# A change to a kernel

A Trainium2 kernel in raw Bass. Each change is traced through the code before it is run; then its result is given, and at the end why.

## The inputs

From the reference program:

~~~python
D_MODEL = 2048
BATCH = 1
SEQ = 256
DEPTH = 1
CHUNK = 64
EPS = 1e-6
NEG_INF = -1e30
D_MIX = D_MODEL
DIFF_WIDTH = D_MIX // 2
GMLP_WIDTH = D_MIX - DIFF_WIDTH
DIFF_HEADS = 8
DIFF_QK_DIM = DIFF_WIDTH // DIFF_HEADS // 2
DIFF_V_DIM = 2 * DIFF_QK_DIM
ROPE_DIMS = DIFF_QK_DIM // 4
ROPE_THETA = 500000.0
Q_BLOCK = 128
GMLP_GROUPS = 8
GMLP_GROUP_CH = GMLP_WIDTH // GMLP_GROUPS
GMLP_LEN = 128
Q_COLS = DIFF_HEADS * 2 * DIFF_QK_DIM
K_COLS = DIFF_HEADS * 2 * DIFF_QK_DIM
V_COLS = DIFF_HEADS * DIFF_V_DIM
U_COLS = GMLP_WIDTH
Z_COLS = GMLP_WIDTH
IN_COLS = Q_COLS + K_COLS + V_COLS + U_COLS + Z_COLS
PEER_HEADS = 8
PEER_N_KEYS = 128
PEER_N_EXPERTS = PEER_N_KEYS * PEER_N_KEYS
PEER_QUERY_DIM = 256
PEER_HALF = PEER_QUERY_DIM // 2
PEER_TOPK = 16
PEER_TOKEN_BLOCK = 128
kernel_name = "hymba_diffattn_gmlp_peer_block"
_drawn_inputs = setup_inputs
def setup_inputs(seed: int = 0) -> dict:
    key = jax.random.key(seed)
    ks = jax.random.split(key, 20)
    f32 = jnp.float32
    nrm = lambda k, shape, s: jax.random.normal(k, shape, f32) * s
    gain = lambda k, shape: 1.0 + 0.02 * jax.random.normal(k, shape, f32)
    return {
        "x": jax.random.normal(ks[0], (BATCH, SEQ, D_MODEL), f32),
        "mix_norm_g": gain(ks[1], (DEPTH, D_MODEL)),
        "w_in": nrm(ks[2], (DEPTH, D_MODEL, IN_COLS), D_MODEL ** -0.5),
        "lambda_q1": nrm(ks[3], (DEPTH, DIFF_QK_DIM), 0.1),
        "lambda_k1": nrm(ks[4], (DEPTH, DIFF_QK_DIM), 0.1),
        "lambda_q2": nrm(ks[5], (DEPTH, DIFF_QK_DIM), 0.1),
        "lambda_k2": nrm(ks[6], (DEPTH, DIFF_QK_DIM), 0.1),
        "subln_g": gain(ks[7], (DEPTH, DIFF_V_DIM)),
        "gmlp_z_norm_g": gain(ks[8], (DEPTH, GMLP_WIDTH)),
        "gmlp_w_s": nrm(ks[9], (DEPTH, GMLP_GROUPS, GMLP_LEN, GMLP_LEN), GMLP_LEN ** -0.5),
        "gmlp_b_s": gain(ks[10], (DEPTH, GMLP_GROUPS, GMLP_LEN)),
        "gmlp_out_g": gain(ks[11], (DEPTH, GMLP_WIDTH)),
        "w_out": nrm(ks[12], (DEPTH, D_MIX, D_MODEL), D_MIX ** -0.5),
        "ffn_norm_g": gain(ks[13], (DEPTH, D_MODEL)),
        "peer_w_q": nrm(ks[14], (DEPTH, D_MODEL, PEER_HEADS * PEER_QUERY_DIM), D_MODEL ** -0.5),
        "peer_sub_keys": nrm(ks[15], (DEPTH, PEER_HEADS, 2, PEER_N_KEYS, PEER_HALF), PEER_HALF ** -0.5),
        "peer_u": nrm(ks[16], (DEPTH, PEER_N_EXPERTS, D_MODEL), D_MODEL ** -0.5),
        "peer_v": nrm(ks[17], (DEPTH, PEER_N_EXPERTS, D_MODEL), 0.3),
        "final_norm_g": gain(ks[18], (D_MODEL,)),
    }
def setup_inputs(seed=0):
    import zlib
    import numpy as np
    out = dict(_drawn_inputs(seed))
    spreads = {}
    factors = {'lambda_q1': 3.294,
     'lambda_q2': 64.0,
     'subln_g': 12.623,
     'gmlp_z_norm_g': 21.557,
     'gmlp_b_s': 18.962,
     'gmlp_out_g': 10.647,
     'ffn_norm_g': 11.407,
     'final_norm_g': 8.046}
    for name, (base, spread) in spreads.items():
        noise = np.random.default_rng([zlib.crc32(name.encode()), seed]).standard_normal(out[name].shape)
        drawn = base * np.exp(spread * noise) if base else spread * noise
        out[name] = __import__('jax').numpy.asarray(drawn.astype(out[name].dtype))
    for name, factor in factors.items():
        out[name] = (out[name] * factor).astype(out[name].dtype)
    return out
~~~

## The kernel

This version passes the check below. Parts that the changes do not touch are left out, as marked.

~~~python
import math
import numpy as np
import concourse.bass as bass
from concourse import mybir
from contextlib import ExitStack
FP32 = mybir.dt.float32
FP32R = mybir.dt.float32r
U32 = mybir.dt.uint32
ALU = mybir.AluOpType
ACT = mybir.ActivationFunctionType
AX = mybir.AxisListType
P = 128
T, D = 256, 2048
TT = T // P
KT = D // P
HALF = D // 2
BANK = 512
HEADS, QK, VD = 8, 64, 128
ROT = 8
CHUNK = 64
GROUPS = 8
EPS = 1e-6
LAMBDA_INIT = 0.8 - 0.6 * math.exp(-0.3 * 0)
PH, TOPK, NKEYS = 8, 16, 128
HC = 2 * PH
FLOOR = -3.0e38
NEG = -1e30
UNIT = 1024
N_PROJ, N_OUT, N_WQ, N_U, N_V = 5 * KT, 2 * KT, 2 * HC, 2 * NKEYS, 2 * NKEYS
OUT0 = N_PROJ
WQ0 = OUT0 + N_OUT
U0 = WQ0 + N_WQ
V0 = U0 + N_U
END = V0 + N_V
RAW_SLOTS, HI_SLOTS, LO_SLOTS = 4, 4, 2
VG = 8
N_VG = NKEYS // VG
SPREAD_BANK = [(4 if s < VG // 2 else 0) + s % 2 for s in range(VG)]
Q_, K_, V_, Z_, U_ = range(5)
COLS = {Z_: 4096, U_: 3072, Q_: 0, K_: 1024, V_: 2048}
ATT0 = 3 * KT
COMBOS = TT * HEADS
STARTS = [3 * c // 2 for c in range(COMBOS)]
BESIDE0, BESIDE1 = ATT0, OUT0 + KT // 2
TOKB = 4
N_BATCH = T // TOKB
E2A = NKEYS // 2
PIECES = HC + 2 + PH + 2 * 7 + 1
PICKS_AT = (14, 24)
ROOTS_AT = (21, 27)
BESIDE_CHOICE = 2
GATES_AT = (10, 20)
BANK0 = (0, 4, 0, 4, 4)
PAIRS = NKEYS // 2
SPREAD1 = PAIRS - N_BATCH // 2
SPREAD2 = N_BATCH // VG
def hybrid_peer_block(nc, x, w_in, w_out, wq_t, keys_t, u_t, peer_v, ws_t, bs_t, gain_t, z_gain, out_gain,
                      subln_gain, final_gain, lambdas, rope, out):
    ctx = ExitStack()
    with ctx:
        base = (nc.sbuf_base + 63) // 64 * 64
        def at(name, off, shape, dt=FP32):
            return nc.alloc_sbuf_tensor_at(name, shape, dt, offset=base + off)
        def sem(name):
            return ctx.enter_context(nc.semaphore(name))
        KB = 1024
        store = at("store", 0, [P, NKEYS, T])
        X = at("X", 0, [P, TT, D])
        GRP = at("GRP", 16 * KB, [P, 5, TT, HALF])
        MIX = at("MIX", 56 * KB, [P, TT, D])
        QT = at("QT", 72 * KB, [P, HEADS, T])
        KTr = at("KTr", 80 * KB, [P, HEADS, T])
        PR = at("PR", 88 * KB, [P, 2, 2, T])
        AM = at("AM", 92 * KB, [P, 2, T])
        AT = at("AT", 94 * KB, [P, 2, P])
        XS = at("XS", 72 * KB, [P, TT, D])
        SQ = at("SQ", 96 * KB, [P, HALF])
        JUNK = at("JUNK", 100 * KB, [P, HALF])
        RT = at("RT", 104 * KB, [P, 4, 2 * HEADS, ROT])
        SQX = at("SQX", 88 * KB, [P, TT, D])
        ZG = at("ZG", 110 * KB, [P, HALF])
        OG = at("OG", 114 * KB, [P, HALF])
        WST = at("WST", 118 * KB, [P, GROUPS, P])
        SG = at("SG", 122 * KB, [P, VD])
        LAMV = at("LAMV", 123 * KB, [P, 4, QK])
        ROPE = at("ROPE", 124 * KB, [P, 2, TT, ROT])
        SC = at("SC", 64 * KB, [P, TT, HC, NKEYS])
        QTQ = at("QTQ", 80 * KB, [P, HC, T])
        KEYS = at("KEYS", 96 * KB, [P, HC, NKEYS])
        CAND = at("CAND", 104 * KB, [P, PH, TOPK, TOPK])
        EQ = at("EQ", 112 * KB, [P, PH, TOPK, TOPK])
# ... lines 92 to 94 left out
        BEST = at("BEST", 126 * KB, [P, PH, TOPK])
        CI = at("CI", 126 * KB + 512, [P, PH, TOPK], U32)
        CIA = at("CIA", 127 * KB, [P, PH, TOPK], U32)
        CF = at("CF", 127 * KB + 512, [P, PH, TOPK])
        ROWS = at("ROWS", 62 * KB, [P, 3, PH * TOPK])
        xT = at("xT", 128 * KB, [P, KT, 2, T], FP32R)
        ACC = at("ACC", 128 * KB, [P, TT, D])
        WHL = at("WHL", 144 * KB, [P, VG, 2, T], FP32R)
        FG = at("FG", 0, [P, D])
        FJ = at("FJ", 8 * KB, [P, HALF])
        RAW = at("RAW", 160 * KB, [P, RAW_SLOTS, UNIT])
        HI = at("HI", 176 * KB, [P, HI_SLOTS, UNIT], FP32R)
        LO = at("LO", 192 * KB, [P, LO_SLOTS, UNIT], FP32R)
        off = [200 * KB]
        def small(name, shape, dt=FP32):
            n = 4 * int(np.prod(shape[1:]))
            t = at(name, off[0], shape, dt)
            off[0] += (n + 31) // 32 * 32
            return t
        IDENT = small("IDENT", [P, P])
        IOTA = small("IOTA", [P, NKEYS])
        EG = small("EG", [P, 3, T])
        GT = small("GT", [P, 2, KT])
        BS = small("BS", [P, GROUPS])
        SS = small("SS", [P, 10])
        GS = small("GS", [P, 2, 3, TT, GROUPS])
        LAM = small("LAM", [P, 8])
        NB = small("NB", [P, 2, 2])
        LS = small("LS", [P, 2, 2])
        RL = small("RL", [P, 2, 2])
        GM = small("GM", [P, 3, PH])
        ONE1 = small("ONE1", [P, TOKB, NKEYS])
        ONE2 = small("ONE2", [P, TOKB, E2A])
        PS = ctx.enter_context(nc.psum_tensor("PS", [P, 8, BANK], FP32))
        x1_dram = nc.dram_tensor("x1_spill", [T, D], FP32).ap()
        raw_ready = [sem(f"raw_ready{i}") for i in range(RAW_SLOTS)]
        hi_ready, used = sem("hi_ready"), sem("used")
        lo_ready = [sem(f"lo_ready{i}") for i in range(LO_SLOTS)]
        x_ready, small_ready = [sem(f"x_ready{i}") for i in range(TT)], sem("small_ready")
        gain_ready, row_scales = sem("gain_ready"), sem("row_scales")
        consts = sem("consts")
        dve_chain = sem("dve_chain")
        sums0 = sem("sums0")
        sums = sem("sums")
        means = sem("means")
        roots = sem("roots")
        rows_ready = sem("rows_ready")
# ... lines 142 to 156 left out
        gelus = sem("gelus")
        one1, one2, one2g, g_done, g_read = sem("one1"), sem("one2"), sem("one2g"), sem("g_done"), sem("g_read")
        w_hi, w_lo, flushed = sem("w_hi"), sem("w_lo"), sem("flushed")
        scaled, act_scaled = sem("scaled"), sem("act_scaled")
        fg_ready, fin, stored = sem("fg_ready"), sem("fin"), sem("stored")
        v_view = peer_v.rearrange("(e j) d -> e j d", j=NKEYS)
        N_SMALL = 10
        block = ctx.enter_context(nc.Block())
        @block.sync
        def _(sp):
            def former(slot, count):
                sp.wait_ge(lo_ready[slot % 2], count)
            def load(n, slot, src):
                if n is not None and n >= RAW_SLOTS:
                    former(slot, n // 2 - 1)
                sp.dma_start(RAW[:, slot, :], src).then_inc(raw_ready[slot], 16)
            sp.dma_start(X[:, 1, :], x[P:T, :]).then_inc(x_ready[1], 16)
            for g in range(5):
                for k in range(KT):
                    n = g * KT + k
                    load(n, n % RAW_SLOTS, w_in[k * P:(k + 1) * P, COLS[g]:COLS[g] + UNIT])
            for g in range(2):
                for k in range(KT):
                    n = OUT0 + g * KT + k
                    load(n, n % RAW_SLOTS, w_out[k * P:(k + 1) * P, g * UNIT:(g + 1) * UNIT])
            for u in range(N_WQ):
                load(WQ0 + u, u % RAW_SLOTS, wq_t[u // 2, :, (u % 2) * UNIT:(u % 2 + 1) * UNIT])
            with sp.Fori(0, N_U // 4) as i:
                for r in range(4):
                    former(r, i * 2 + ((U0 + r) // 2 - 1))
                    load(None, r,
                         u_t[bass.ds(i * 2 + r // 2, 1), :, (r % 2) * UNIT:(r % 2 + 1) * UNIT]
                         .rearrange("a p n -> p (a n)"))
            with sp.Fori(0, N_VG) as g:
                for u in range(2 * VG):
                    h, jj = divmod(u, VG)
                    former(u, g * VG + ((V0 + u) // 2 - 1))
                    load(None, u % RAW_SLOTS,
                         v_view[:, bass.ds(g * VG + jj, 1), h * UNIT:(h + 1) * UNIT]
                         .rearrange("p a n -> p (a n)"))
            for tt in range(TT):
                sp.wait_ge(fin, tt + 1)
                sp.dma_start(out[tt * P:(tt + 1) * P, :], ACC[:, tt, :]).then_inc(stored, 16)
            sp.wait_ge(stored, 16 * TT)
        @block.gpsimd
        def _(pool):
            nc.gpsimd.memset(IDENT[:], 0.0).then_inc(consts, 1)
            nc.gpsimd.iota(IOTA[:], [[1, NKEYS]], base=0, channel_multiplier=0,
                           allow_small_or_imprecise_dtypes=True).then_inc(consts, 1)
            pool.wait_ge(consts, 2)
            nc.gpsimd.affine_select(out=IDENT[:], in_=IDENT[:], compare_op=ALU.not_equal, fill=1.0, base=0,
                                    pattern=[[-1, P]], channel_multiplier=1).then_inc(consts, 1)
            pool.dma_start(GT[:], gain_t).then_inc(gain_ready, 16)
            loads = [
                (BS[:], bs_t), (WST[:], ws_t),
                (ZG[:], z_gain.broadcast_to([P, HALF])), (OG[:], out_gain.broadcast_to([P, HALF])),
                (SG[:], subln_gain.broadcast_to([P, VD])),
                (LAMV[:].rearrange("p a b -> p (a b)"), lambdas.broadcast_to([P, 4 * QK])),
                (ROPE[:], rope),
            ]
            for dst, src in loads:
                pool.dma_start(dst, src).then_inc(small_ready, 16)
            pool.wait_ge(small_ready, 16 * len(loads))
            pool.wait_ge(consts, 3)
            nc.gpsimd.memset(WST[CHUNK:P, :, 0:CHUNK], 0.0).then_inc(consts, 1)
            pool.wait_ge(consts, 4)
            for n in range(BESIDE0 + 1, BESIDE1, 2):
                pool.wait_ge(hi_ready, n + 1)
                pool.wait_ge(used, n - (LO_SLOTS - 1))
                nc.gpsimd.tensor_tensor(LO[:, n % 2, :], RAW[:, n % 4, :], HI[:, n % 4, :].bitcast(FP32),
                                        ALU.subtract).then_inc(lo_ready[n % 2], 1)
            pool.wait_ge(tr_lo, 24)
            pool.dma_start(KEYS[:], keys_t).then_inc(keys_ready, 16)
            pool.wait_ge(x1_ready, 8)
            for tt in range(TT):
                pool.dma_start(x1_dram[tt * P:(tt + 1) * P, :], X[:, tt, :]).then_inc(x1_saved, 16)
            with pool.Fori(BESIDE_CHOICE, SPREAD1) as i:
                for r in (1, 3):
                    pool.wait_ge(hi_ready, i * 4 + (U0 + r + 1))
                    pool.wait_ge(used, i * 4 + (U0 + r - (LO_SLOTS - 1)))
                    nc.gpsimd.tensor_tensor(LO[:, r % 2, :], RAW[:, r, :], HI[:, r, :].bitcast(FP32),
                                            ALU.subtract).then_inc(lo_ready[r % 2], 1)
            for of_both in (0, N_BATCH):
                with pool.Fori(0, N_BATCH) as b:
                    pool.wait_ge(one2, b + (of_both + 1))
                    nc.gpsimd.tensor_tensor(ONE2[:], ONE2[:], EG[:, 2, bass.ds(b * TOKB, TOKB)].unsqueeze(2)
                                            .broadcast_to([P, TOKB, E2A]), ALU.mult).then_inc(one2g, 1)
            pool.wait_ge(used, V0 + 16 * 9)
            pool.dma_start(FG[:], final_gain.broadcast_to([P, D])).then_inc(fg_ready, 16)
        @block.scalar
        def _(act):
            def hi_part(slot):
                nc.scalar.activation(HI[:, slot, :], RAW[:, slot, :], ACT.Copy).then_inc(hi_ready, 1)
            def hi(n):
                act.wait_ge(raw_ready[n % 4], 16 * (n // RAW_SLOTS + 1))
                if n >= HI_SLOTS:
                    act.wait_ge(used, n - (HI_SLOTS - 1))
                hi_part(n % 4)
            def hi_at(it, per, u):
                act.wait_ge(raw_ready[u % 4], it * (4 * per) + 16 * (u // 4 + 1))
                act.wait_ge(used, it * per + (u - (HI_SLOTS - 1)))
                hi_part(u % 4)
            n_sums = [0]
            def squares(src, col, junk):
                if n_sums[0]:
                    act.wait_ge(sums, n_sums[0])
                n_sums[0] += 1
                nc.scalar.activation(junk, src, ACT.Square, accum_out=SS[:, col:col + 1]).then_inc(sums, 1)
            def root(count, dst):
                act.wait_ge(means, count)
                nc.scalar.activation(dst, dst, ACT.Sqrt).then_inc(roots, 1)
            def transposed_hi(kp, bank, count, gain):
                act.wait_ge(tr_done, count)
                for k in (2 * kp, 2 * kp + 1):
                    src = PS[:, bank, (k % 2) * T:(k % 2 + 1) * T]
                    if gain is None:
                        ins = nc.scalar.activation(xT[:, k, 0, :], src, ACT.Copy)
                    else:
                        ins = nc.scalar.activation(xT[:, k, 0, :], src, ACT.Copy, scale=GT[:, gain, k:k + 1])
                ins.then_inc(tr_hi, 1)
            act.dma_start(X[:, 0, :], x[0:P, :]).then_inc(x_ready[0], 16)
            act.wait_ge(gain_ready, 16)
            for kp in range(4):
                transposed_hi(kp, 4 + kp, kp + 1, 0)
# ... lines 281 to 285 left out
                transposed_hi(kp, kp, kp + 1, 0)
                hi(kp + 1)
            for tt in range(TT):
                act.wait_ge(x_ready[tt], 16)
                nc.scalar.activation(SQX[:, tt, :], X[:, tt, :], ACT.Square, accum_out=SS[:, tt:tt + 1]).then_inc(sums0, 1)
                hi(9 + tt)
            root(1, SS[:, 6:8])
            def copy_out(g):
                act.wait_ge(row_scales, 1)
                for tt in range(TT):
                    for c in range(2):
                        act.wait_ge(used, KT * (g + 1))
                        nc.scalar.activation(GRP[:, g, tt, c * BANK:(c + 1) * BANK], PS[:, BANK0[g] + 2 * tt + c, :],
                                             ACT.Gelu_apprx_tanh if g == U_ else ACT.Copy,
                                             scale=SS[:, 8 + tt:9 + tt]).then_inc(evac, 1)
            def heads_out(b):
                act.wait_ge(qk_tr, b + 1)
                nc.scalar.activation((QT, KTr)[b // 4][:, 2 * (b % 4):2 * (b % 4) + 2, :],
                                     PS[:, b, :].rearrange("p (a b) -> p a b", a=2), ACT.Copy).then_inc(qk_out, 1)
# ... lines 305 to 321 left out
            def head_out(c):
                tt, h = divmod(c, HEADS)
                act.wait_ge(pv_done, c + 1)
                nc.scalar.activation(MIX[:, tt, h * VD:(h + 1) * VD], PS[:, 3, 0:VD], ACT.Copy).then_inc(pv_out, 1)
# ... lines 326 to 382 left out
            def gelu(pair, count):
                act.wait_ge(tile_out, count)
                part = store[:, bass.ds(pair * 2, 2), :]
                nc.scalar.activation(part, part, ACT.Gelu_apprx_tanh).then_inc(gelus, 1)
            def first_scores_out(tt):
                for b in range(4):
                    act.wait_ge(sc_done, 4 * tt + b + 1)
                    nc.scalar.activation(SC[:, tt, 4 * b:4 * b + 4, :],
                                         PS[:, 4 + b, :].rearrange("p (a b) -> p a b", b=NKEYS), ACT.Copy).then_inc(sc_out, 1)
            def picks_to_rows(tt):
                act.wait_ge(picks_tr, tt + 1)
                nc.scalar.activation(EG[:, :, tt * P:(tt + 1) * P],
                                     PS[:, 7 - tt, 0:3 * P].rearrange("p (a b) -> p a b", b=P), ACT.Copy).then_inc(picks_out, 1)
            def pair_hi(i):
                for r in range(4):
                    hi_at(i, 4, U0 + r)
# ... lines 399 to 412 left out
            def weight_hi(g, s):
                act.wait_ge(used, g * 16 + (V0 - 16 + 9 + s))
                nc.scalar.activation(WHL[:, s, 0, :], store[:, bass.ds(g * VG + s, 1), :].rearrange("p a t -> p (a t)"),
                                     ACT.Copy).then_inc(w_hi, 1)
# ... lines 417 to 426 left out
            def values(g, first=False, late=False, next_late=False):
                for u in range(2 * VG):
                    if not (first and u < 3):
                        hi_at(g, 2 * VG, V0 + u)
                    if late and u == 2:
                        act.wait_ge(g_read, 2 * N_BATCH)
                        for s in range(4):
                            weight_hi(g, s)
                    if late and u == 3:
                        for s in range(4, 8):
                            weight_hi(g, s)
                    if not late and u < 4:
                        weight_hi(g, u + 4)
                    if u >= 12 and not next_late:
                        weight_hi(g + 1, u - 12)
# ... lines 442 to 448 left out
            values(N_VG - 1, next_late=True)
            act.wait_ge(flushed, 8 * N_VG - 4)
            act.wait_ge(fg_ready, 16)
            for tt in range(TT):
                squares(ACC[:, tt, 0:HALF], tt, FJ[:])
            for tt in range(TT):
                act.wait_ge(flushed, 8 * N_VG - 2 + 2 * tt)
                squares(ACC[:, tt, HALF:D], 2 + tt, FJ[:])
            root(7, SS[:, 6:8])
            act.wait_ge(scaled, 1)
            nc.scalar.activation(ACC[:, 1, :], ACC[:, 1, :], ACT.Copy, scale=SS[:, 9:10]).then_inc(act_scaled, 1)
        @block.vector
        def _(dve):
            chain = [0]
            v = nc.vector
            def link(ins):
                chain[0] += 1
                ins.then_inc(dve_chain, 1)
                dve.wait_ge(dve_chain, chain[0])
            def split(u):
                v.tensor_tensor(LO[:, u % 2, :], RAW[:, u % 4, :], HI[:, u % 4, :].bitcast(FP32),
                                ALU.subtract).then_inc(lo_ready[u % 2], 1)
            def lo(n):
                if BESIDE0 <= n < BESIDE1 and n % 2:
                    return
                dve.wait_ge(hi_ready, n + 1)
                if n >= LO_SLOTS:
                    dve.wait_ge(used, n - (LO_SLOTS - 1))
                split(n)
            def lo_at(it, per, u):
                dve.wait_ge(hi_ready, it * per + (u + 1))
                dve.wait_ge(used, it * per + (u - (LO_SLOTS - 1)))
                split(u)
            def mean(dst, src, n):
                v.tensor_scalar(dst, src, 1.0 / n, EPS, ALU.mult, ALU.add).then_inc(means, 1)
            def transposed_lo(kp, bank, count, gain):
                dve.wait_ge(tr_hi, count)
                for k in (2 * kp, 2 * kp + 1):
                    src = PS[:, bank, (k % 2) * T:(k % 2 + 1) * T]
                    hi_part = xT[:, k, 0, :].bitcast(FP32)
                    if gain is None:
                        ins = v.tensor_tensor(xT[:, k, 1, :], src, hi_part, ALU.subtract)
                    else:
                        ins = v.scalar_tensor_tensor(xT[:, k, 1, :], src, GT[:, gain, k:k + 1], hi_part,
                                                     ALU.mult, ALU.subtract)
                ins.then_inc(tr_lo, 1)
            def scale_rows(tt):
                v.tensor_scalar(XS[:, tt, :], X[:, tt, :], SS[:, 8 + tt:9 + tt], None, ALU.mult).then_inc(rows_ready, 1)
            for kp in range(4):
                transposed_lo(kp, 4 + kp, kp + 1, 0)
                if kp < 2:
# ... lines 500 to 511 left out
            def group_sums(rows, which, tt):
                link(v.tensor_tensor(SQ[:], rows, rows, ALU.mult))
                link(v.tensor_reduce(GS[:, which, 0, tt, :], SQ[:].rearrange("p (a b) -> p a b", b=P), AX.X, ALU.add))
            def group_scale(rows, which, tt, gain):
                link(v.reciprocal(GS[:, which, 2, tt, :], GS[:, which, 1, tt, :]))
                by = rows.rearrange("p (a b) -> p a b", b=P)
                link(v.tensor_tensor(by, by, GS[:, which, 2, tt, :].unsqueeze(2).broadcast_to([P, 8, P]), ALU.mult))
                return v.tensor_tensor(by, by, gain, ALU.mult)
# ... lines 520 to 530 left out
            def minus_lambda():
                maps = SQ[:, 0:2 * QK].rearrange("p (a b) -> p a b", a=2)
                link(v.tensor_tensor(maps, LAMV[:, 0:4:2, :], LAMV[:, 1:4:2, :], ALU.mult))
                v.tensor_reduce(LAM[:, 0:2], maps, AX.X, ALU.add).then_inc(lam_sums, 1)
# ... lines 535 to 611 left out
            mean(SS[:, 6:8], SS[:, 0:2], HALF)
            dve.wait_ge(roots, 5)
            link(v.reciprocal(SS[:, 8:10], SS[:, 6:8]))
            lo(OUT0 + 6)
            for tt in range(TT):
                v.scalar_tensor_tensor(MIX[:, tt, HALF:D], MIX[:, tt, HALF:D], SS[:, 8 + tt:9 + tt], OG[:],
                                       ALU.mult, ALU.mult).then_inc(rows_ready, 1)
            for kp in range(4, 8):
                transposed_lo(kp, kp, 8 + kp + 1, None)
            def residual(g, b):
                tt, c = divmod(b, 2)
                cols = slice(g * UNIT + c * BANK, g * UNIT + (c + 1) * BANK)
                v.tensor_tensor(X[:, tt, cols], PS[:, 4 * g + b, :], X[:, tt, cols], ALU.add).then_inc(x1_ready, 1)
            for n in range(OUT0 + 8, WQ0 + 2):
                lo(n)
                if OUT0 + KT + 2 <= n < OUT0 + KT + 6:
                    residual(0, n - OUT0 - KT - 2)
            for b in range(4):
                residual(1, b)
            dve.wait_ge(sums, 6)
            link(v.tensor_tensor(SS[:, 4:6], SS[:, 0:2], SS[:, 2:4], ALU.add))
            mean(SS[:, 6:8], SS[:, 4:6], D)
            dve.wait_ge(roots, 6)
            link(v.reciprocal(SS[:, 8:10], SS[:, 6:8]))
            for tt in range(TT):
                scale_rows(tt)
            for kp in range(KT // 2):
                transposed_lo(kp, kp, 16 + kp + 1, 1)
            def add_halves(dst, bank):
                v.tensor_reduce(dst, PS[:, bank, :].rearrange("p (a t) -> p t a", a=2), AX.X, ALU.add).then_inc(tile_out, 1)
            def query(c):
                dve.wait_ge(used, WQ0 + 2 * c + 2)
                add_halves(QTQ[:, c, :], c % 2)
            for n in range(WQ0 + 2, U0 + 2):
# ... lines 646 to 693 left out
            def score(j, bank, units):
                dve.wait_ge(used, units)
                add_halves(store[:, bass.ds(j, 1), :].rearrange("p a t -> p (a t)"), bank)
# ... lines 697 to 702 left out
            def piece(i):
                tt = 0 if done[0] < PIECES else 1
                if done[tt] < PIECES:
                    next(pieces[tt])
                    done[tt] += 1
# ... lines 708 to 725 left out
            def apply_gates(b, bank, j0, count):
                dve.wait_ge(g_done, count + 1)
                part = store[:, j0:j0 + E2A, bass.ds(b * TOKB, TOKB)]
                v.tensor_tensor(part, part, PS[:, bank, 0:TOKB * E2A]
                                .rearrange("p (t j) -> p j t", t=TOKB), ALU.mult).then_inc(g_read, 1)
            def pair(i, first=False):
                for r in range(4):
                    lo_at(i, 4, U0 + r)
                    b = (i - SPREAD1) * 2 + r // 2
                    if r % 2 == 0:
                        one_hot(ONE2, 1, b, b, 0, one2)
                        one_hot(ONE1, 0, b, b, 0, one1)
                        if first and r == 2:
                            dve.wait_ge(gelus, SPREAD1)
                        if not (first and r == 0):
                            apply_gates(b - 1, 2 + (r // 2 + 1) % 2, 0, b - 1)
                    if r == 1:
                        score(i * 2 - 1, 1, i * 4 + U0)
                    if r == 3:
                        score(i * 2, 0, i * 4 + (U0 + 2))
# ... lines 746 to 748 left out
            def weight_lo(g, s):
                dve.wait_ge(w_hi, g * VG + (s + 1))
                v.tensor_tensor(WHL[:, s, 1, :], store[:, bass.ds(g * VG + s, 1), :].rearrange("p a t -> p (a t)"),
                                WHL[:, s, 0, :].bitcast(FP32), ALU.subtract).then_inc(w_lo, 1)
            def flush(g, h, b, onto_first):
                dve.wait_ge(used, g * 16 + (V0 + 8 * h + 8))
                tt, c = divmod(b, 2)
                cols = slice(h * UNIT + c * BANK, h * UNIT + (c + 1) * BANK)
                if not onto_first:
                    dve.wait_ge(flushed, g * 8 + (4 * h + b - 7))
                v.tensor_tensor(ACC[:, tt, cols], PS[:, 4 * h + b, :], ACC[:, tt, cols], ALU.add).then_inc(flushed, 1)
            def values(g, first=False, second=False, spread=True, late=False, next_late=False):
                for u in range(2 * VG):
                    lo_at(g, 2 * VG, V0 + u)
                    if u % 2 == 0 and (spread or late and u == 0):
                        b = g * VG + u // 2
                        s = (u // 2 - 1) % VG
                        if spread:
                            one_hot(ONE2, 1, b, b + N_BATCH, E2A, one2)
                            one_hot(ONE1, 0, b, b + N_BATCH, 0, one1)
                        if first and u == 0:
                            apply_gates(N_BATCH - 1, 3, 0, N_BATCH - 1)
                        else:
                            if first and u == 2:
                                dve.wait_ge(gelus, PAIRS)
                            apply_gates(b - 1, SPREAD_BANK[s], E2A, b + (N_BATCH - 1))
                    if u == 0 and (first or late):
                        if first:
                            score(NKEYS - 1, 1, V0)
                        for s in range(4):
                            weight_lo(g, s)
                    if u < 4:
                        weight_lo(g, u + 4)
                    if u >= 12 and not next_late:
                        weight_lo(g + 1, u - 12)
                    if u % 2 and u < VG and not first:
                        flush(g - 1, 1, u // 2, second)
                    if u % 2 and u > VG:
                        if first and u == VG + 1:
                            dve.wait_ge(x1_back, 16 * TT)
                        flush(g, 0, u // 2 - 4, first)
# ... lines 790 to 795 left out
            with dve.Fori(SPREAD2 + 1, N_VG - 1) as g:
                values(g, spread=False)
            values(N_VG - 1, spread=False, next_late=True)
            for b in range(4):
                flush(N_VG - 1, 1, b, False)
            dve.wait_ge(sums, 10)
            link(v.tensor_tensor(SS[:, 4:6], SS[:, 0:2], SS[:, 2:4], ALU.add))
            mean(SS[:, 6:8], SS[:, 4:6], D)
            dve.wait_ge(roots, 7)
            v.reciprocal(SS[:, 8:10], SS[:, 6:8]).then_inc(scaled, 1)
            dve.wait_ge(scaled, 1)
            v.scalar_tensor_tensor(ACC[:, 0, :], ACC[:, 0, :], SS[:, 8:9], FG[:], ALU.mult, ALU.mult).then_inc(fin, 1)
            dve.wait_ge(act_scaled, 1)
            v.tensor_tensor(ACC[:, 1, :], ACC[:, 1, :], FG[:], ALU.mult).then_inc(fin, 1)
        @block.tensor
        def _(pe):
            mm = nc.tensor.matmul
            def transpose_tiles(src, tiles, bank, tt):
                for k in tiles:
                    b = bank + (k - tiles[0]) // 2
                    last = nc.tensor.transpose(PS[:, b, (k % 2) * T + tt * P:(k % 2) * T + (tt + 1) * P],
                                               src[:, tt, k * P:(k + 1) * P], IDENT[:])
                    if tt == TT - 1 and k % 2:
                        last.then_inc(tr_done, 1)
            def row_unit(u, bank, high, low, first, last, free=None):
                h, l = HI[:, u % 4, :], LO[:, u % 2, :]
                for tt in range(TT):
                    if free:
                        free(tt)
                    for c in range(2):
                        cols = slice(c * BANK, (c + 1) * BANK)
                        mm(PS[:, bank + 2 * tt + c, :], high(tt), h[:, cols], start=first, stop=False)
                        mm(PS[:, bank + 2 * tt + c, :], high(tt), l[:, cols], start=False, stop=False)
                    for c in range(2):
                        cols = slice(c * BANK, (c + 1) * BANK)
                        ins = mm(PS[:, bank + 2 * tt + c, :], low(tt), h[:, cols], start=False, stop=last)
                ins.then_inc(used, 1)
            def column_unit(u, bank, ready=None):
                for kk in range(KT // 2):
                    k = (KT // 2) * (u % 2) + kk
# ... lines 836 to 842 left out
                    if not kk:
                        ins = mm(PS[:, bank, 0:T], LO[:, u % 2, cols], xT[:, k, 0, :], start=False, stop=False)
                ins.then_inc(used, 1)
            def x_part(k, part):
                return lambda tt: xT[:, k, part, tt * P:(tt + 1) * P]
            def lo_wait(n):
                pe.wait_ge(lo_ready[n % 2], n // 2 + 1)
            pe.wait_ge(consts, 3)
            for tt in range(TT):
                pe.wait_ge(x_ready[tt], 16)
                transpose_tiles(X, range(8), 4, tt)
            def heads_transposed(b):
                g = (Q_, K_)[b // 4]
                pe.wait_ge(roped, 2 * g + 2)
                for h in (2 * (b % 4), 2 * (b % 4) + 1):
                    for tt in range(TT):
                        last = nc.tensor.transpose(PS[:, b, (h % 2) * T + tt * P:(h % 2) * T + (tt + 1) * P],
                                                   GRP[:, g, tt, h * P:(h + 1) * P], IDENT[:])
                last.then_inc(qk_tr, 1)
            def scores(c):
                tt, h = divmod(c, HEADS)
# ... lines 864 to 887 left out
            for g in range(5):
                for k in range(KT):
# ... lines 890 to 895 left out
                    if k == 0 and g in (V_, U_):
                        pe.wait_ge(evac, 4 * (g - 1))
                        if g == U_:
                            def free(tt):
                                pe.wait_ge(evac, 4 * Z_ + 2 * tt + 2)
                    if k == 0 and g == V_:
# ... lines 902 to 905 left out
                    row_unit(n, BANK0[g], x_part(k, 0), x_part(k, 1), k == 0, k == KT - 1, free)
                    if g == Q_ and k == 1:
                        pe.wait_ge(tr_lo, 4)
                        for tt in range(TT):
                            transpose_tiles(X, range(8, KT), 4, tt)
                    if g in (K_, V_) and 8 <= k < 12:
                        heads_transposed(4 * (g - 1) + k - 8)
# ... lines 913 to 937 left out
            for g in range(2):
                for k in range(KT):
                    n = OUT0 + g * KT + k
                    if g == 0:
# ... lines 942 to 944 left out
                        if k == 7:
                            pe.wait_ge(sz_read, 16)
                            pe.wait_ge(rows_ready, 2)
                            for tt in range(TT):
                                transpose_tiles(MIX, range(8, 16), 4, tt)
                    elif k == 0:
                        pe.wait_ge(tr_lo, 16)
                    lo_wait(n)
                    row_unit(n, 4 * g, x_part(k, 0), x_part(k, 1), k == 0, k == KT - 1)
            pe.wait_ge(x1_ready, 8)
            for tt in range(TT):
                pe.wait_ge(rows_ready, 2 + tt + 1)
                transpose_tiles(XS, range(KT), 0, tt)
            for u in range(N_WQ):
                lo_wait(WQ0 + u)
                if u % 2 == 0 and u >= 4:
                    pe.wait_ge(tile_out, u // 2 - 1)
                column_unit(u, (u // 2) % 2, (lambda k: pe.wait_ge(tr_lo, 16 + max(2, k // 2 + 1))) if u < 2 else None)
            def spread(bank, count, again=True):
                pe.wait_ge(one1, count + 1)
                pe.wait_ge(one2g, count + 1)
# ... lines 966 to 971 left out
            def pair(i, spreads=False, first=False):
                for r in range(4):
                    pe.wait_ge(lo_ready[r % 2], i * 2 + ((U0 + r) // 2 + 1))
                    if r % 2 == 0:
                        pe.wait_ge(tile_out, i * 2 + (HC + r // 2 - 1))
                    column_unit(r, r // 2)
                    if spreads and r % 2 == 0:
                        spread(2 + r // 2, (i - SPREAD1) * 2 + r // 2, again=not first)
            def picks_transposed(tt):
                pe.wait_ge(picks, tt + 1)
                for r in range(3):
                    last = nc.tensor.transpose(PS[:, 7 - tt, r * P:(r + 1) * P], ROWS[:, r, :], IDENT[:])
                last.then_inc(picks_tr, 1)
# ... lines 985 to 1005 left out
            with pe.Fori(SPREAD1 + 1, PAIRS) as i:
                pair(i, spreads=True)
            pe.wait_ge(tile_out, HC + NKEYS - 1)
            def values(g, first=False, spreads=True):
                for u in range(2 * VG):
                    h, jj = divmod(u, VG)
                    pe.wait_ge(lo_ready[u % 2], g * VG + ((V0 + u) // 2 + 1))
                    if h == 0:
                        pe.wait_ge(w_lo, g * VG + (jj + 1))
                    if jj == 0 and not first:
                        pe.wait_ge(flushed, g * 8 + (4 * h - 4))
                    if jj == 0 and first and h == 0:
                        pe.wait_ge(tile_out, HC + NKEYS)
                    if jj == 0 and spreads:
                        pe.wait_ge(g_read, g * VG + (N_BATCH + 4 * h))
                    row_unit(u, 4 * h, lambda tt: WHL[:, jj, 0, tt * P:(tt + 1) * P],
                             lambda tt: WHL[:, jj, 1, tt * P:(tt + 1) * P], jj == 0, jj == VG - 1)
                    if spreads and u % 2 == 0:
                        s = u // 2
                        if s % 4 < 2 and not (first and s < 2):
                            pe.wait_ge(flushed, g * 8 + s - 3)
                        spread(SPREAD_BANK[s], g * VG + (N_BATCH + s))
            values(0, first=True)
            with pe.Fori(1, SPREAD2) as g:
                values(g)
            pe.wait_ge(g_read, 2 * N_BATCH)
            with pe.Fori(SPREAD2, N_VG) as g:
                values(g, spreads=False)
def kernel(**inputs):
    import concourse.bacc as bacc
    from concourse.bass_utils import run_bass_kernel_spmd
    a = {k: np.asarray(w) for k, w in inputs.items()}
    inv = (500000.0 ** (-np.arange(0, 2 * ROT, 2, dtype=np.float32) / np.float32(2 * ROT))).astype(np.float32)
    ang = np.arange(T, dtype=np.float32)[:, None] * inv[None, :]
    rope = np.stack([np.cos(ang), np.sin(ang)]).astype(np.float32)
    arrays = {
        "x": a["x"].reshape(T, D),
        "w_in": a["w_in"][0],
        "w_out": a["w_out"][0],
        "wq_t": a["peer_w_q"][0].reshape(KT, P, HC, P).transpose(2, 1, 0, 3).reshape(HC, P, D),
        "keys_t": a["peer_sub_keys"][0].transpose(3, 0, 1, 2).reshape(P, HC, NKEYS),
        "u_t": a["peer_u"][0].reshape(NKEYS, NKEYS, KT, P).transpose(1, 3, 2, 0).reshape(NKEYS, P, D),
        "peer_v": a["peer_v"][0],
        "ws_t": a["gmlp_w_s"][0].transpose(2, 0, 1),
        "bs_t": a["gmlp_b_s"][0].T,
        "gain_t": np.stack([a["mix_norm_g"][0].reshape(KT, P), a["ffn_norm_g"][0].reshape(KT, P)]).transpose(2, 0, 1),
        "z_gain": a["gmlp_z_norm_g"].reshape(1, HALF),
        "out_gain": a["gmlp_out_g"].reshape(1, HALF),
        "subln_gain": a["subln_g"].reshape(1, VD),
        "final_gain": a["final_norm_g"].reshape(1, D),
        "lambdas": np.concatenate([a["lambda_q1"], a["lambda_k1"], a["lambda_q2"], a["lambda_k2"]], axis=1),
        "rope": rope.reshape(2, TT, P, ROT).transpose(2, 0, 1, 3),
    }
    arrays = {k: np.ascontiguousarray(w) for k, w in arrays.items()}
    nc = bacc.Bacc("TRN2", target_bir_lowering=False, num_devices=1)
    args = [nc.dram_tensor(k, w.shape, mybir.dt.from_np(w.dtype), kind="ExternalInput").ap() for k, w in arrays.items()]
    out = nc.dram_tensor("out", [T, D], FP32, kind="ExternalOutput").ap()
    hybrid_peer_block(nc, *args, out)
    got = run_bass_kernel_spmd(nc, [arrays], core_ids=[0]).results[0]["out"]
    return got.reshape(1, T, D)
~~~

## The check

Each version is built for the chip and then run in the instruction-level simulator with its race detector on. The run must end, and the outputs must be finite and agree with the reference within bounds. A version can fail by a data race, a semaphore race, a deadlock, NaN or inf, wrong values, a read of memory that it has not written, or a refusal by the build. The simulator fills memory that was never written with NaN and refuses most reads of bytes that still belong to an earlier tile.

## Change 1, to the kernel above

~~~diff
--- before.py
+++ after.py
@@ -130,11 +130,13 @@
         raw_ready = [sem(f"raw_ready{i}") for i in range(RAW_SLOTS)]
         hi_ready, used = sem("hi_ready"), sem("used")
         lo_ready = [sem(f"lo_ready{i}") for i in range(LO_SLOTS)]
-        x_ready, small_ready = [sem(f"x_ready{i}") for i in range(TT)], sem("small_ready")
+        x_ready, small_ready = [sem(f"x_ready{i}") for i in range(2)], sem("small_ready")
         gain_ready, row_scales = sem("gain_ready"), sem("row_scales")
         consts = sem("consts")
         dve_chain = sem("dve_chain")
         sums0 = sem("sums0")
+        warm = sem("warm")
+        bank_done = sem("bank_done")
         sums = sem("sums")
         means = sem("means")
         roots = sem("roots")
@@ -157,7 +159,7 @@
         gelus = sem("gelus")
         one1, one2, one2g, g_done, g_read = sem("one1"), sem("one2"), sem("one2g"), sem("g_done"), sem("g_read")
         w_hi, w_lo, flushed = sem("w_hi"), sem("w_lo"), sem("flushed")
-        scaled, act_scaled = sem("scaled"), sem("act_scaled")
+        scaled, act_scaled, gained = sem("scaled"), sem("act_scaled"), sem("gained")
         fg_ready, fin, stored = sem("fg_ready"), sem("fin"), sem("stored")
         v_view = peer_v.rearrange("(e j) d -> e j d", j=NKEYS)
         N_SMALL = 10
@@ -170,10 +172,13 @@
                 if n is not None and n >= RAW_SLOTS:
                     former(slot, n // 2 - 1)
                 sp.dma_start(RAW[:, slot, :], src).then_inc(raw_ready[slot], 16)
-            sp.dma_start(X[:, 1, :], x[P:T, :]).then_inc(x_ready[1], 16)
+            sp.dma_start(X[:, 1, 0:HALF], x[P:T, 0:HALF]).then_inc(x_ready[0], 16)
             for g in range(5):
                 for k in range(KT):
                     n = g * KT + k
+                    if n == 2:
+                        for tt in range(TT):
+                            sp.dma_start(X[:, tt, HALF:D], x[tt * P:(tt + 1) * P, HALF:D]).then_inc(x_ready[1], 16)
                     load(n, n % RAW_SLOTS, w_in[k * P:(k + 1) * P, COLS[g]:COLS[g] + UNIT])
             for g in range(2):
                 for k in range(KT):
@@ -195,9 +200,11 @@
                          v_view[:, bass.ds(g * VG + jj, 1), h * UNIT:(h + 1) * UNIT]
                          .rearrange("p a n -> p (a n)"))
             for tt in range(TT):
-                sp.wait_ge(fin, tt + 1)
-                sp.dma_start(out[tt * P:(tt + 1) * P, :], ACC[:, tt, :]).then_inc(stored, 16)
-            sp.wait_ge(stored, 16 * TT)
+                for half, done in enumerate((act_scaled, fin)):
+                    cols = slice(half * HALF, (half + 1) * HALF)
+                    sp.wait_ge(done, tt + 1)
+                    sp.dma_start(out[tt * P:(tt + 1) * P, cols], ACC[:, tt, cols]).then_inc(stored, 16)
+            sp.wait_ge(stored, 16 * 2 * TT)
         @block.gpsimd
         def _(pool):
             nc.gpsimd.memset(IDENT[:], 0.0).then_inc(consts, 1)
@@ -274,7 +281,9 @@
                     else:
                         ins = nc.scalar.activation(xT[:, k, 0, :], src, ACT.Copy, scale=GT[:, gain, k:k + 1])
                 ins.then_inc(tr_hi, 1)
-            act.dma_start(X[:, 0, :], x[0:P, :]).then_inc(x_ready[0], 16)
+            act.dma_start(X[:, 0, 0:HALF], x[0:P, 0:HALF]).then_inc(x_ready[0], 16)
+            act.wait_ge(consts, 3)
+            nc.scalar.activation(SS[:, 4:5], IDENT[:, 0:1], ACT.Copy).then_inc(warm, 1)
             act.wait_ge(gain_ready, 16)
             for kp in range(4):
                 transposed_hi(kp, 4 + kp, kp + 1, 0)
@@ -286,7 +295,8 @@
                 transposed_hi(kp, kp, kp + 1, 0)
                 hi(kp + 1)
             for tt in range(TT):
-                act.wait_ge(x_ready[tt], 16)
+                act.wait_ge(x_ready[0], 16 * TT)
+                act.wait_ge(x_ready[1], 16 * TT)
                 nc.scalar.activation(SQX[:, tt, :], X[:, tt, :], ACT.Square, accum_out=SS[:, tt:tt + 1]).then_inc(sums0, 1)
                 hi(9 + tt)
             root(1, SS[:, 6:8])
@@ -451,12 +461,15 @@
             act.wait_ge(fg_ready, 16)
             for tt in range(TT):
                 squares(ACC[:, tt, 0:HALF], tt, FJ[:])
+            nc.scalar.activation(GM[:, 2, 0:1], GM[:, 1, 0:1], ACT.Sqrt).then_inc(warm, 1)
             for tt in range(TT):
                 act.wait_ge(flushed, 8 * N_VG - 2 + 2 * tt)
                 squares(ACC[:, tt, HALF:D], 2 + tt, FJ[:])
-            root(7, SS[:, 6:8])
-            act.wait_ge(scaled, 1)
-            nc.scalar.activation(ACC[:, 1, :], ACC[:, 1, :], ACT.Copy, scale=SS[:, 9:10]).then_inc(act_scaled, 1)
+            for tt in range(TT):
+                root(7 + tt, SS[:, 6 + tt:7 + tt])
+                act.wait_ge(scaled, tt + 1)
+                act.wait_ge(gained, tt + 1)
+                nc.scalar.activation(ACC[:, tt, 0:HALF], ACC[:, tt, 0:HALF], ACT.Copy, scale=SS[:, 8 + tt:9 + tt])                    .then_inc(act_scaled, 1)
         @block.vector
         def _(dve):
             chain = [0]
@@ -492,8 +505,6 @@
                         ins = v.scalar_tensor_tensor(xT[:, k, 1, :], src, GT[:, gain, k:k + 1], hi_part,
                                                      ALU.mult, ALU.subtract)
                 ins.then_inc(tr_lo, 1)
-            def scale_rows(tt):
-                v.tensor_scalar(XS[:, tt, :], X[:, tt, :], SS[:, 8 + tt:9 + tt], None, ALU.mult).then_inc(rows_ready, 1)
             for kp in range(4):
                 transposed_lo(kp, 4 + kp, kp + 1, 0)
                 if kp < 2:
@@ -621,8 +632,10 @@
             def residual(g, b):
                 tt, c = divmod(b, 2)
                 cols = slice(g * UNIT + c * BANK, g * UNIT + (c + 1) * BANK)
+                if g == 1:
+                    dve.wait_ge(*((bank_done, b + 1) if b < 3 else (used, WQ0)))
                 v.tensor_tensor(X[:, tt, cols], PS[:, 4 * g + b, :], X[:, tt, cols], ALU.add).then_inc(x1_ready, 1)
-            for n in range(OUT0 + 8, WQ0 + 2):
+            for n in range(OUT0 + 8, WQ0 + 1):
                 lo(n)
                 if OUT0 + KT + 2 <= n < OUT0 + KT + 6:
                     residual(0, n - OUT0 - KT - 2)
@@ -633,8 +646,11 @@
             mean(SS[:, 6:8], SS[:, 4:6], D)
             dve.wait_ge(roots, 6)
             link(v.reciprocal(SS[:, 8:10], SS[:, 6:8]))
-            for tt in range(TT):
-                scale_rows(tt)
+            for half in range(2):
+                for tt in range(TT):
+                    cols = slice(half * HALF, (half + 1) * HALF)
+                    v.tensor_scalar(XS[:, tt, cols], X[:, tt, cols], SS[:, 8 + tt:9 + tt], None, ALU.mult)                        .then_inc(rows_ready, 1)
+            lo(WQ0 + 1)
             for kp in range(KT // 2):
                 transposed_lo(kp, kp, 16 + kp + 1, 1)
             def add_halves(dst, bank):
@@ -750,8 +766,11 @@
                 dve.wait_ge(w_hi, g * VG + (s + 1))
                 v.tensor_tensor(WHL[:, s, 1, :], store[:, bass.ds(g * VG + s, 1), :].rearrange("p a t -> p (a t)"),
                                 WHL[:, s, 0, :].bitcast(FP32), ALU.subtract).then_inc(w_lo, 1)
-            def flush(g, h, b, onto_first):
-                dve.wait_ge(used, g * 16 + (V0 + 8 * h + 8))
+            def flush(g, h, b, onto_first, final=False):
+                if final and b < 3:
+                    dve.wait_ge(bank_done, 3 + b + 1)
+                else:
+                    dve.wait_ge(used, g * 16 + (V0 + 8 * h + 8))
                 tt, c = divmod(b, 2)
                 cols = slice(h * UNIT + c * BANK, h * UNIT + (c + 1) * BANK)
                 if not onto_first:
@@ -796,17 +815,22 @@
             with dve.Fori(SPREAD2 + 1, N_VG - 1) as g:
                 values(g, spread=False)
             values(N_VG - 1, spread=False, next_late=True)
-            for b in range(4):
-                flush(N_VG - 1, 1, b, False)
-            dve.wait_ge(sums, 10)
-            link(v.tensor_tensor(SS[:, 4:6], SS[:, 0:2], SS[:, 2:4], ALU.add))
-            mean(SS[:, 6:8], SS[:, 4:6], D)
-            dve.wait_ge(roots, 7)
-            v.reciprocal(SS[:, 8:10], SS[:, 6:8]).then_inc(scaled, 1)
-            dve.wait_ge(scaled, 1)
-            v.scalar_tensor_tensor(ACC[:, 0, :], ACC[:, 0, :], SS[:, 8:9], FG[:], ALU.mult, ALU.mult).then_inc(fin, 1)
-            dve.wait_ge(act_scaled, 1)
-            v.tensor_tensor(ACC[:, 1, :], ACC[:, 1, :], FG[:], ALU.mult).then_inc(fin, 1)
+            dve.wait_ge(fg_ready, 16)
+            for tt in range(TT):
+                dve.wait_ge(sums, 2 * 4 + tt + 1)
+                v.tensor_tensor(ACC[:, tt, 0:HALF], ACC[:, tt, 0:HALF], FG[:, 0:HALF], ALU.mult).then_inc(gained, 1)
+            for tt in range(TT):
+                for c in range(2):
+                    flush(N_VG - 1, 1, 2 * tt + c, False, final=True)
+            for tt in range(TT):
+                dve.wait_ge(sums, 2 * 4 + 2 + tt + 1)
+                link(v.tensor_tensor(SS[:, 4 + tt:5 + tt], SS[:, tt:tt + 1], SS[:, 2 + tt:3 + tt], ALU.add))
+                mean(SS[:, 6 + tt:7 + tt], SS[:, 4 + tt:5 + tt], D)
+                dve.wait_ge(roots, 7 + tt)
+                v.reciprocal(SS[:, 8 + tt:9 + tt], SS[:, 6 + tt:7 + tt]).then_inc(scaled, 1)
+                dve.wait_ge(scaled, tt + 1)
+                v.scalar_tensor_tensor(ACC[:, tt, HALF:D], ACC[:, tt, HALF:D], SS[:, 8 + tt:9 + tt], FG[:, HALF:D],
+                                       ALU.mult, ALU.mult).then_inc(fin, 1)
         @block.tensor
         def _(pe):
             mm = nc.tensor.matmul
@@ -817,11 +841,20 @@
                                                src[:, tt, k * P:(k + 1) * P], IDENT[:])
                     if tt == TT - 1 and k % 2:
                         last.then_inc(tr_done, 1)
-            def row_unit(u, bank, high, low, first, last, free=None):
+            def row_unit(u, bank, high, low, first, last, free=None, by_bank=False):
                 h, l = HI[:, u % 4, :], LO[:, u % 2, :]
                 for tt in range(TT):
                     if free:
                         free(tt)
+                    if by_bank:
+                        for c in range(2):
+                            out_bank, cols = PS[:, bank + 2 * tt + c, :], slice(c * BANK, (c + 1) * BANK)
+                            mm(out_bank, high(tt), h[:, cols], start=first, stop=False)
+                            mm(out_bank, high(tt), l[:, cols], start=False, stop=False)
+                            ins = mm(out_bank, low(tt), h[:, cols], start=False, stop=last)
+                            if 2 * tt + c < 3:
+                                ins.then_inc(bank_done, 1)
+                        continue
                     for c in range(2):
                         cols = slice(c * BANK, (c + 1) * BANK)
                         mm(PS[:, bank + 2 * tt + c, :], high(tt), h[:, cols], start=first, stop=False)
@@ -849,7 +882,7 @@
                 pe.wait_ge(lo_ready[n % 2], n // 2 + 1)
             pe.wait_ge(consts, 3)
             for tt in range(TT):
-                pe.wait_ge(x_ready[tt], 16)
+                pe.wait_ge(x_ready[0], 16 * TT)
                 transpose_tiles(X, range(8), 4, tt)
             def heads_transposed(b):
                 g = (Q_, K_)[b // 4]
@@ -906,6 +939,7 @@
                     row_unit(n, BANK0[g], x_part(k, 0), x_part(k, 1), k == 0, k == KT - 1, free)
                     if g == Q_ and k == 1:
                         pe.wait_ge(tr_lo, 4)
+                        pe.wait_ge(x_ready[1], 16 * TT)
                         for tt in range(TT):
                             transpose_tiles(X, range(8, KT), 4, tt)
                     if g in (K_, V_) and 8 <= k < 12:
@@ -950,11 +984,14 @@
                     elif k == 0:
                         pe.wait_ge(tr_lo, 16)
                     lo_wait(n)
-                    row_unit(n, 4 * g, x_part(k, 0), x_part(k, 1), k == 0, k == KT - 1)
+                    row_unit(n, 4 * g, x_part(k, 0), x_part(k, 1), k == 0, k == KT - 1, by_bank=n == WQ0 - 1)
             pe.wait_ge(x1_ready, 8)
             for tt in range(TT):
                 pe.wait_ge(rows_ready, 2 + tt + 1)
-                transpose_tiles(XS, range(KT), 0, tt)
+                transpose_tiles(XS, range(8), 0, tt)
+            for tt in range(TT):
+                pe.wait_ge(rows_ready, 4 + tt + 1)
+                transpose_tiles(XS, range(8, KT), 4, tt)
             for u in range(N_WQ):
                 lo_wait(WQ0 + u)
                 if u % 2 == 0 and u >= 4:
@@ -1006,7 +1043,7 @@
             with pe.Fori(SPREAD1 + 1, PAIRS) as i:
                 pair(i, spreads=True)
             pe.wait_ge(tile_out, HC + NKEYS - 1)
-            def values(g, first=False, spreads=True):
+            def values(g, first=False, spreads=True, last=False):
                 for u in range(2 * VG):
                     h, jj = divmod(u, VG)
                     pe.wait_ge(lo_ready[u % 2], g * VG + ((V0 + u) // 2 + 1))
@@ -1019,7 +1056,8 @@
                     if jj == 0 and spreads:
                         pe.wait_ge(g_read, g * VG + (N_BATCH + 4 * h))
                     row_unit(u, 4 * h, lambda tt: WHL[:, jj, 0, tt * P:(tt + 1) * P],
-                             lambda tt: WHL[:, jj, 1, tt * P:(tt + 1) * P], jj == 0, jj == VG - 1)
+                             lambda tt: WHL[:, jj, 1, tt * P:(tt + 1) * P], jj == 0, jj == VG - 1,
+                             by_bank=last and u == 2 * VG - 1)
                     if spreads and u % 2 == 0:
                         s = u // 2
                         if s % 4 < 2 and not (first and s < 2):
@@ -1029,8 +1067,9 @@
             with pe.Fori(1, SPREAD2) as g:
                 values(g)
             pe.wait_ge(g_read, 2 * N_BATCH)
-            with pe.Fori(SPREAD2, N_VG) as g:
+            with pe.Fori(SPREAD2, N_VG - 1) as g:
                 values(g, spreads=False)
+            values(N_VG - 1, spreads=False, last=True)
 def kernel(**inputs):
     import concourse.bacc as bacc
     from concourse.bass_utils import run_bass_kernel_spmd
~~~

### Trace

1. Hunks in order.
 - Semaphores: `x_ready` gets a literal 2; `warm`, `bank_done` and `gained` are new.
 - sync: X arrives as column halves. Output leaves as four half-row stores, gated by `act_scaled` and `fin`.
 - scalar, start: half an X load, plus a one-column Copy from IDENT into SS[:, 4:5]. The SQX squares wait for both `x_ready` semaphores.
 - scalar, end: a Sqrt on GM, then root, scale and `act_scaled` per `tt`, with `gained` waits.
 - vector, middle: `residual(1, b)` waits on `bank_done` or `used`. XS is scaled in halves, and `lo(WQ0 + 1)` moves after it.
 - vector, end: final flushes by bank, a gain multiply counted on `gained`, then statistics per `tt`.
 - tensor: `row_unit` gains `by_bank`. XS transposes are split into banks 0-3 and 4-7. The last values group is peeled off its loop.

2. Do the shared `x_ready` counts distinguish their loads? `x_ready[0]` gets 16 from sync (tile 1, left half) and 16 from scalar (tile 0, left half). Both readers wait for `16 * TT` = 32, which is the full sum, so no partial mix satisfies them. `x_ready[1]` gets two sync loads, and its readers also wait for 32. The transposes of `range(8)` read columns 0..1023 after the first; `range(8, KT)` reads 1024..2047 after `pe.wait_ge(x_ready[1], 16 * TT)`. The right-half loads are issued before raw load 2, with no wait in front. Every byte has its wait.

3. Is the warm Copy legal and ordered? IDENT is final at `consts` 3, and `act.wait_ge(consts, 3)` precedes the read. SS[:, 4:5] is written again by vector only after `dve.wait_ge(sums, 6)`, and those increments come from later scalar instructions. The Trainium skill's PSUM page states ScalarE's queue is strict FIFO. No printed line reads that column before the rewrite.

4. What about `bank_done` in the out projection? With `n == WQ0 - 1`, four bank passes run and the first three increment: values 1, 2, 3. Each third matmul has `stop=last`, here True, as k is 15. `residual(1, 0..2)` wait for 1, 2, 3, and b = 3 waits for `used` >= WQ0, posted by the fourth bank's last matmul, since `ins.then_inc(used, 1)` follows the loop. PE meanwhile writes a different bank from the one vector reads. The product set per bank is unchanged: high·h, high·l, low·h. These counts agree.

5. XS halves and `rows_ready`. MIX scaling leaves it at 2. The new order gives 3 (left, tt 0), 4 (left, tt 1), 5 (right, tt 0), 6 (right, tt 1). PE waits 3 and 4 before tiles 0..7, then 5 and 6 before tiles 8..15. Banks are 0..3 then 4..7, the same as k // 2 before, and `tr_done` still rises once per odd k in the tt = 1 pass. All eight residual reads are complete at `pe.wait_ge(x1_ready, 8)`.
 The moved `lo(WQ0 + 1)` needs `used` >= WQ0, already reached when the last residual ran, and its `hi_ready`. PE needs that LO only at query unit 1, after its transposes, so vector does not wait on that unit. The scalar side's placement of the matching `hi` is left out.

6. Peeled values group. `pe.Fori(SPREAD2, N_VG - 1)` runs g = 8..14, then g = 15 uses integer arguments. At u = 15, h = 1, bank = 4, jj = 7, and `by_bank` is true. `bank_done` goes 4, 5, 6. The final flush waits 4, 5, 6 for b = 0..2 and `used` V0 + 256 for b = 3. The counts match.

7. The GM Sqrt. GM's writers are in left-out lines, so the sign of GM[:, 1, 0] is not visible. The result in GM[:, 2, 0:1] has no printed later reader. This stays unjudged.

8. Now the running value of `sums`. The old tail waits `dve.wait_ge(sums, 10)` before reading SS[:, 0:4], written by exactly four final `squares` calls. Is the value before them 6? The x1 statistics wait `dve.wait_ge(sums, 6)` before summing SS[:, 0:2] and SS[:, 2:4]; that wait is unchanged. The initial two X squares count on `sums0`, not `sums`. The scalar lines between are left out, but the printed total fixes them: were the final total above 10, the passing version's wait would not cover its last square; were it below, it would never pass. So the total is 10 and the four final calls raise 6 to 7, 8, 9, 10.
 The diff neither adds nor removes a `squares` call.

9. Which calls raise which value? Left half tt 0 gives 7, left half tt 1 gives 8. The right half of tt 0 gives 9, of tt 1 gives 10. The new vector tail runs first:
 `dve.wait_ge(sums, 2 * 4 + tt + 1)`
 For tt = 0 this asks for 9, and for tt = 1 it asks for 10. The left-half gain multiply only needs 7 and 8, so both thresholds are two too high. Does 9 still arrive without vector's help?

10. Scalar reaches 9 through `act.wait_ge(flushed, 8 * N_VG - 2 + 2 * tt)` with tt = 0, that is 8·16 - 2 = 126. `flushed` before vector's tail: groups 0..14 give 8 each (their second halves flushed in the following group), 120, and group 15's first half gives 4, so 124. This matches scalar's earlier wait `8 * N_VG - 4`. The last four increments come only from `flush(N_VG - 1, 1, 2 * tt + c, False, final=True)`, which stands after the gain loop in vector's stream.
 Vector waits for `sums` 9. Scalar stands at `sums` 8, waiting for `flushed` 126. `flushed` stays at 124, because its writer is the blocked vector stream. PE can finish all its matmuls without breaking this ring. FG's load only needs `used` V0 + 144, so `fg_ready` is no help either.

11. The rest of the tail, briefly. The later waits `2 * 4 + 2 + tt + 1` ask for 11 and 12, beyond the total of 10, so they could never pass even if the first ring were absent. The count 8 would fit a program in which the two initial squares also raised `sums`; here they raise `sums0`. `means` 7, 8 and `roots` 7, 8 are consistent, and the sync stores would wait for `act_scaled` and `fin`, which never rise.

12. Weighing. The early load split, XS split and per-bank handoffs close on their counts. The GM operand is unseen, and its possible bad value is not established by any line. The stall in steps 9 and 10 happens on every schedule: vector at `sums` >= 9 with value 8, scalar at `flushed` >= 126 with value 124. The forecast is a hang in the final normalisation, before any output store.

Verdict before the run: it deadlocks (chance of passing: 3 in 100).

### Result

The version deadlocked.

~~~text
DeadlockException: Deadlock detected!
simulate(): machine quiescent with 7 timeline(s) still parked — deadlock:
  Core 0: ACT waits for DVE, DVE waits for ACT.
  The program has branches, so an instruction said to be still to come may never run.
  Core 0: ACT is stuck at I-2651 (EventSemaphore, just before kernel.py:271): flushed (Sem164) is 124 and must be >= 126. DVE I-5805 (TensorTensor, kernel.py:778) would add 1, but comes 3 instructions after I-5800, where DVE is stuck; 3 more instructions would add to it.
  Core 0: DVE is stuck at I-5800 (TensorTensor, kernel.py:821): sums (Sem118) is 8 and must be >= 9. ACT I-2652 (Activation, kernel.py:271) would add 1, but comes 1 instruction after I-2651, where ACT is stuck; 1 more instruction would add to it.
  Core 0: PL is stuck at I-10394 (EventSemaphore, just after kernel.py:252): barrier_Pool_Activation_PE_DVE_SP_gather (Sem96) is 1 and must be >= 4. SP I-10391 (Drain, just after kernel.py:206) would add 1, but comes 5 instructions after I-569, where SP is stuck; 2 more instructions would add to it.
  Core 0: SP is stuck at I-569 (DMACopy, kernel.py:206): act_scaled (Sem166) is 0 and must be >= 1. ACT I-2660 (Activation, kernel.py:472) would add 1, but comes 6 instructions after I-2651, where ACT is stuck; 1 more instruction would add to it.
  Core 0: PE is stuck at I-10388 (EventSemaphore, just after kernel.py:854): barrier_Pool_Activation_PE_DVE_SP_release (Sem97) is 0 and must be >= 1. PL I-10395 (EventSemaphore) would add 4, but comes 1 instruction after I-10394, where PL is stuck.
~~~

## Trying a fix

Steps 9 to 11 found it: `sums` is 8 where DVE needs 9, so ACT's `flushed` stays at 124 below 126. The base must be 6, as in `dve.wait_ge(sums, 6)`: gains wait for 7 and 8, statistics for 9 and 10.

~~~diff
--- before.py
+++ after.py
@@ -818,5 +818,5 @@
             dve.wait_ge(fg_ready, 16)
             for tt in range(TT):
-                dve.wait_ge(sums, 2 * 4 + tt + 1)
+                dve.wait_ge(sums, 6 + tt + 1)
                 v.tensor_tensor(ACC[:, tt, 0:HALF], ACC[:, tt, 0:HALF], FG[:, 0:HALF], ALU.mult).then_inc(gained, 1)
             for tt in range(TT):
@@ -824,5 +824,5 @@
                     flush(N_VG - 1, 1, 2 * tt + c, False, final=True)
             for tt in range(TT):
-                dve.wait_ge(sums, 2 * 4 + 2 + tt + 1)
+                dve.wait_ge(sums, 6 + 2 + tt + 1)
                 link(v.tensor_tensor(SS[:, 4 + tt:5 + tt], SS[:, tt:tt + 1], SS[:, 2 + tt:3 + tt], ALU.add))
                 mean(SS[:, 6 + tt:7 + tt], SS[:, 4 + tt:5 + tt], D)
~~~

The gain multiplies pass at 7 and 8, after ACT has read each left half. The flushes then raise `flushed` to 126 and 128, which releases squares 9 and 10 and the statistics. `means`, `roots`, `scaled` and `gained` continue from matching counts. The remaining risk is the unseen sign of GM[:, 1, 0] under Sqrt, or a value fault the stall hid. No new storage or semaphore is added. Chance of passing: 90 in 100.

The patched version passed the check.

The run bears out the new thresholds and the counts after them, and shows that the Sqrt on GM, which the forecast left open, fails nothing in this check. The patched version was not run on a chip. The patch cures the fault: each wait asks for the square it needs, and the gain multiplies can still run before the final flushes. It gives up no part of the change. Neither hunk was run alone.

## Why change 1 failed

The deciding rule comes from the code: a wait can be met only by increments that can be issued without it, and here the missing increment needed flushes placed later in the waiter's own stream. In the passing kernel the final flushes stood before `dve.wait_ge(sums, 10)`, and 10 is the true total. The semaphores belong to the kernel, so a chip would hang too (not run).

The trace in hindsight. The forecast was right, and steps 8 to 10 decided it. The message bears out the counts of steps 9 and 10; it does not print the 6 of step 8, which follows from the reported value less the two left-half squares.

Step 8 inferred that 6 across left-out scalar lines, from the passing kernel's total; the run confirms it. Step 3's claim about when SS[:, 4:5] is rewritten also rests on left-out vector lines.

Step 11's waits for 11 and 12 are a second fault that the first one hid. By the count they would have blocked by themselves, though no run tested that, and the patched version lowers them too.

To carry over. When a wait on a running semaphore is added, moved or split, recount the value from the increments on that semaphore, then check that the increment each wait needs is not itself behind something later in the waiter's own stream.
